# A change to a kernel

A Trainium2 kernel in Tile for eight cores. Each change is traced through the code before it is run; then its result is given, and at the end why.

## The inputs

From the reference program:

~~~python
D_MODEL = 1024
BATCH = 1
SEQ = 2048
DEPTH = 1
N_META = 16
SSM_WIDTH = D_MODEL // 2
SSM_GROUP = 16
SSM_GROUPS = SSM_WIDTH // SSM_GROUP
SSM_STATE = 64
MLSTM_WIDTH = D_MODEL // 2
MLSTM_HEADS = 4
MLSTM_HEAD_DIM = MLSTM_WIDTH // MLSTM_HEADS
MLSTM_CHUNK = 64
QK_CONV = 4
FFN_DIM = 2816
FFN_CONV = 3
NORM_EPS = 1e-6
PAD_LOG_INPUT_GATE = -1e4
IN_WIDTHS = (SSM_WIDTH, MLSTM_WIDTH, MLSTM_WIDTH, MLSTM_WIDTH, MLSTM_WIDTH, MLSTM_HEADS, MLSTM_HEADS, D_MODEL, D_MODEL)
IN_SPLITS = tuple(int(s) for s in np.cumsum(IN_WIDTHS)[:-1])
N_IN = int(sum(IN_WIDTHS))
kernel_name = 'hybrid_s5_mlstm_gated_trunk'
~~~

The reference program's inputs, by name, type and shape, before any split over the cores:

~~~text
x: bfloat16 [1, 2048, 1024]
meta_tokens: bfloat16 [16, 1024]
g_mix_pre: bfloat16 [1, 1024]
g_mix_post: bfloat16 [1, 1024]
w_in: bfloat16 [1, 1024, 4616]
b_gates: bfloat16 [1, 8]
ssm_lambda_re: bfloat16 [1, 32, 64]
ssm_lambda_im: bfloat16 [1, 32, 64]
ssm_b_re: bfloat16 [1, 32, 64, 16]
ssm_b_im: bfloat16 [1, 32, 64, 16]
ssm_c_re: bfloat16 [1, 32, 16, 64]
ssm_c_im: bfloat16 [1, 32, 16, 64]
ssm_d: bfloat16 [1, 32, 16]
ssm_log_dt: bfloat16 [1, 32]
w_ssm_glu: bfloat16 [1, 512, 512]
w_qk_conv: bfloat16 [1, 4, 1024]
b_qk_conv: bfloat16 [1, 1024]
g_head_norm: bfloat16 [1, 512]
w_branch_ssm: bfloat16 [1, 512, 1024]
w_branch_mlstm: bfloat16 [1, 512, 1024]
w_out: bfloat16 [1, 1024, 1024]
g_ffn_pre: bfloat16 [1, 1024]
g_ffn_post: bfloat16 [1, 1024]
w_ffn_gate: bfloat16 [1, 1024, 2816]
w_ffn_up: bfloat16 [1, 1024, 2816]
w_ffn_conv: bfloat16 [1, 3, 2816]
b_ffn_conv: bfloat16 [1, 2816]
w_ffn_down: bfloat16 [1, 2816, 1024]
~~~

## The kernel

This version passes the check below. Parts that the changes do not touch are left out, as marked.

~~~python
import math
from contextlib import ExitStack
import concourse.bass as bass
from concourse import mybir
BF = mybir.dt.bfloat16
F32 = mybir.dt.float32
I32 = mybir.dt.int32
ACT = mybir.ActivationFunctionType
ALU = mybir.AluOpType
AX = mybir.AxisListType
GROUPS = [list(range(8))]
MAGIC = 12582912.0
EPS = 1e-6
TWO_PI = 6.283185
QK_SCALE = 128 ** -0.5
TOK0 = 112
NT = 275
C_TAIL = 129
NTAIL = 258
HALVES = ((0, 130), (130, 128))
def input_shard_spec():
    return {}
def _window(ap, offset, dims):
    return bass.AP(ap.tensor, ap.offset + offset, [list(ap.ap[0])] + [list(d) for d in dims])
def kernel(tc, ins, outs):
    nc = tc.nc
    V, A, G, S, T = nc.vector, nc.scalar, nc.gpsimd, nc.sync, nc.tensor
# ... lines 28 to 31 left out
    persist = tc.tile_pool(name="persist", bufs=1)
    slabs = tc.tile_pool(name="slabs", bufs=8)
    psb = tc.psum_pool(name="psb", bufs=2)
    with persist as pp, slabs as wp, psb as ps:
        def bank(dtype=F32, n=512, name="bank", tag="b"):
            return ps.tile([128, n], dtype, tag=tag, name=name, bufs=4 if tag == "b" else 2)
        def slab(name):
            return wp.tile([128, 4096], BF, tag="slab", name=name)
        def hold(ins, after):
            if after is not None:
                tc.add_manual_dep(ins.ins, after.ins.name, mybir.DependencyInfo(mybir.DependencyClass.Sync, mybir.DependencyReason.DATA), reason="pace")
        def load_cols(src, c0, name, nk=8, n=512, after=None):
            t = slab(name)
            v = t[:, 0:nk * n].rearrange("p (k n) -> p k n", k=nk)
            hold(S.dma_start(out=v, in_=src[:, 0:nk, c0:c0 + n]), after)
            return v
        head_cm = tc.tile_pool(name="head", bufs=1)
        hp = head_cm.__enter__()
        st = rn = hp
        xin = st.tile([128, 4, 1024], BF, tag="early", name="xin")
        x0, x1, x2, gpre = xin[:, 0, :], xin[:, 1, :], xin[0:19, 2, :], xin[:, 3, :]
        xs = [x0, x1, x2]
        wgt = st.tile([128, 8, 8], BF, name="wgt")
        bg = st.tile([128, 8], BF, name="bg")
        cw_st = st.tile([40, 128], BF, name="cw_st")
        w_in = ins["w_in"][0].rearrange("(k p) n -> p k n", p=128)
        A.dma_start(out=x2[0:16, :], in_=ins["meta_tokens"][:, :])
        A.dma_start(out=gpre, in_=ins["g_mix_pre"][0].partition_broadcast(128))
        A.dma_start(out=wgt[:], in_=w_in[:, :, 2560:2568])
# ... lines 61 to 63 left out
        b_st = st.tile([64, 2, 4, 16], BF, name="b_st")
        for i, nm in enumerate(("ssm_b_re", "ssm_b_im")):
            S.dma_start(out=b_st[:, i], in_=ins[nm][0].rearrange("(m s) p h -> s p m h", s=8)[bass.ds(pid, 1), :, :, :].squeeze(0))
        d_st = st.tile([4, 16], BF, name="d_st")
        S.dma_start(out=d_st[:], in_=ins["ssm_d"][0].rearrange("(m s) h -> s m h", s=8)[bass.ds(pid, 1), :, :].squeeze(0))
        wk = load_cols(w_in, 1024, "wk")
        A.dma_start(out=bg[:], in_=ins["b_gates"][0].partition_broadcast(128))
        A.dma_start(out=cw_st[0:32, :], in_=ins["w_qk_conv"][0].rearrange("t (m p) -> (t m) p", p=128))
        ident = pp.tile([128, 128], BF, name="ident")
        identf = pp.tile([128, 128], F32, name="identf")
        onesr = pp.tile([128, 128], F32, name="onesr")
        V.memset(onesr[:], 1.0)
        G.affine_select(out=identf[:], in_=onesr[:], pattern=[[-1, 128]], compare_op=ALU.is_equal, fill=0.0, base=0, channel_multiplier=1)
        V.tensor_copy(ident[:], identf[:])
        triu = hp.tile([128, 128], F32, name="triu")
        G.affine_select(out=triu[:], in_=onesr[:], pattern=[[1, 128]], compare_op=ALU.is_ge, fill=0.0, base=0, channel_multiplier=-1)
        maskn = hp.tile([128, 128], BF, name="maskn")
        V.tensor_scalar(maskn[:], triu[:], 1.0, 1e30, op0=ALU.subtract, op1=ALU.mult)
        onesc = pp.tile([128, 2], F32, name="onesc")
        V.memset(onesc[:], 1.0)
        onesb = pp.tile([128, 1], BF, name="onesb")
        V.memset(onesb[:], 1.0)
        mhalf = pp.tile([128, 4], F32, name="mhalf")
        V.memset(mhalf[:], -0.5)
        m0t = st.tile([128, 8], F32, name="m0t")
        V.memset(m0t[:], 0.0)
        V.memset(m0t[:, 0:1], 1.0)
        m0 = st.tile([128, 1], F32, name="m0")
        V.tensor_copy(m0[:], m0t[:, bass.ds(pidv, 1)])
        m1 = st.tile([128, 1], F32, name="m1")
        V.tensor_scalar(m1[:], m0[:], -1.0, 1.0, op0=ALU.mult, op1=ALU.add)
        selc = hp.tile([96, 32], BF, name="selc")
        for b in range(3):
            V.tensor_copy(selc[32 * b:32 * b + 32, :], identf[32 * b:32 * b + 32, 32 * b:32 * b + 32])
        def rstd_pool(outt, ssq, n, eps):
            p, f = ssq.shape[0], ssq.shape[1]
            G.tensor_scalar(outt, ssq, 1.0 / n, eps, op0=ALU.mult, op1=ALU.add)
            return G.tensor_tensor(outt, outt, mhalf[0:p, 0:f], op=ALU.pow)
        lam_st = st.tile([4, 2, 64], BF, name="lam_st")
        for i, nm in enumerate(("ssm_lambda_re", "ssm_lambda_im")):
            G.dma_start(out=lam_st[:, i, :], in_=ins[nm][0].rearrange("(m s) p -> s m p", s=8)[bass.ds(pidg, 1), :, :].squeeze(0))
        ldt = st.tile([128, 4], BF, name="ldt")
# ... lines 106 to 109 left out
        c_st = st.tile([16, 2, 4, 64], BF, name="c_st")
# ... lines 111 to 113 left out
        fv_st = st.tile([108, 128], BF, name="fv_st")
# ... lines 115 to 119 left out
        gfpost = pp.tile([128, 1024], BF, name="gfpost")
        S.dma_start(out=gfpost[:], in_=ins["g_ffn_post"][0].partition_broadcast(128))
        wv = load_cols(w_in, 1536, "wv")
        lam_d = st.tile([4, 2, 2, 64], BF, name="lam_d")
# ... lines 124 to 127 left out
        lam = st.tile([128, 8], F32, name="lam")
        V.tensor_copy(lam[:], tp[:, 0:8])
        lre, lim = lam[:, 0:4], lam[:, 4:8]
        nl = st.tile([128, 33], F32, name="nl")
        nm_ = st.tile([128, 128], F32, name="nm_")
# ... lines 133 to 135 left out
        ph = st.tile([128, 2], F32, name="ph")
        sg = st.tile([128, 2], F32, name="sg")
# ... lines 138 to 140 left out
        sm = st.tile([128, 24, 4], F32, name="sm")
        def sc(i):
            return sm[:, i, :]
        dt, xx, th, tr, r_, T1, E1, mag, sn, cs, sh, nr, ni, den, zr, zi, t16, T16, r16, tmp, tmp2 = (sc(i) for i in range(21))
        A.activation(dt, ldt[:], ACT.Exp)
        V.tensor_tensor(xx, lre, dt, op=ALU.mult)
        V.tensor_tensor(th, lim, dt, op=ALU.mult)
        V.tensor_scalar(tr, th, 1.0 / (2 * math.pi), None, op0=ALU.mult)
        def frac(dst, src, tmpt, eng=V):
            eng.tensor_scalar(tmpt, src, MAGIC, MAGIC, op0=ALU.add, op1=ALU.subtract)
            eng.tensor_tensor(dst, src, tmpt, op=ALU.subtract)
        frac(tr, tr, r_)
        magr = st.tile([128, 4, 33], F32, name="magr")
        V.tensor_tensor(magr[:], xx.unsqueeze(2).to_broadcast([128, 4, 33]), nl[:].unsqueeze(1).to_broadcast([128, 4, 33]), op=ALU.mult)
        mexp = A.activation(magr[:], magr[:], ACT.Exp)
        A.activation(T1, xx, ACT.Tanh, scale=0.5)
        A.activation(T16, xx, ACT.Tanh, scale=8.0)
        hT = pp.tile([128, 8, 387], BF, name="hT")
        xT = pp.tile([128, 8, 275], BF, name="xT")
        V.memset(hT[:, :, 0:TOK0], 0.0)
        xna = st.tile([128, 3, 1024], BF, tag="xq", name="xna")
        rows = [128, 128, 19]
        hcol = [131, 259, 112]
        for i in range(3):
            r = rows[i]
            xn = xna[0:r, i, :]
            ssq = st.tile([r, 1], F32, tag=f"ssq{i}", name="ssq")
# ... lines 168 to 171 left out
            rs = st.tile([r, 1], F32, tag=f"rs{i}", name="rs")
# ... lines 173 to 183 left out
        pool_after.enter_context(tc.issue_after(g_last.ins))
        V.tensor_scalar(hT[:, :, 128:131], hT[:, :, 128:131], m1[:], None, op0=ALU.mult)
        v_last = V.scalar_tensor_tensor(hT[:, :, 128:131], hT[:, :, 125:128], m0[:], hT[:, :, 128:131], op0=ALU.mult, op1=ALU.add)
        tp = bank(BF, 1024)
        T.transpose(tp[:, 0:40], cw_st[:], ident[0:40, 0:40])
        cwf = hp.tile([128, 40], F32, name="cwf")
        V.tensor_copy(cwf[:], tp[:, 0:40])
        grecv = hp.tile([128, 8, 6], F32, name="grecv")
        krecv = hp.tile([128, 8, NT], BF, name="krecv")
        vrecv = hp.tile([128, 8, 195], BF, name="vrecv")
        qrecv = hp.tile([128, 8, NT], BF, name="qrecv")
        urecv = hp.tile([128, 8, 136], BF, name="urecv")
        ex_cm = tc.collective(replica_groups=GROUPS, shared_outs=[grecv[:], krecv[:], vrecv[:], qrecv[:], urecv[:]], sems=5)
        ex1 = ex_cm.__enter__()
        def exchange(cc, i, dst, src, pattern, **kw):
            inc = cc.remote_dma_broadcast_einops(dst, src, remote_sem=cc.sems[i], rearrange=pattern, **kw)
            cc.wait_inc(cc.sems[i], inc, acquire=[dst])
        gps = bank()
        tokc = [0, 131, 259]
# ... lines 203 to 205 left out
        gt = st.tile([128, 3, 8], F32, name="gt")
        V.tensor_tensor(gt[:], gps[:, 0:24].rearrange("p (i g) -> p i g", i=3), bg[:].unsqueeze(1).to_broadcast([128, 3, 8]), op=ALU.add)
        gsend = hp.tile([128, 4, 2, 3, 2], F32, name="gsend")
        fpre = gt[:, :, 4:8]
        ga_ = st.tile([128, 3, 4], F32, name="ga_")
        V.scalar_tensor_tensor(ga_[:], fpre, -1.0, fpre, op0=ALU.mult, op1=ALU.max)
        A.activation(ga_[:], ga_[:], ACT.Exp, scale=-1.0)
        with tc.issue_after(mexp.ins):
            ln = A.activation(ga_[:], ga_[:], ACT.Ln, bias=1.0)
        lf = st.tile([128, 3, 4], F32, name="lf")
        V.scalar_tensor_tensor(lf[:], fpre, 0.0, ga_[:], op0=ALU.min, op1=ALU.subtract)
        pm = st.tile([128, 1], F32, name="pm")
        G.affine_select(out=pm[:], in_=onesc[:, 0:1], pattern=[[0, 1]], compare_op=ALU.is_ge, fill=0.0, base=-112, channel_multiplier=1)
        pmb = st.tile([128, 1], F32, name="pmb")
        V.tensor_scalar(pmb[:], pm[:], 1.0, 1e4, op0=ALU.subtract, op1=ALU.mult)
        V.tensor_scalar(lf[:, 0, :], lf[:, 0, :], pm[:], None, op0=ALU.mult)
        V.tensor_scalar(gt[:, 0, 0:4], gt[:, 0, 0:4], pm[:], pmb[:], op0=ALU.mult, op1=ALU.add)
        for d in range(2):
            V.tensor_copy(gsend[:, :, d, :, 0], gt[:, :, 0:4].rearrange("p i h -> p h i"))
            V.tensor_copy(gsend[:, :, d, :, 1], lf[:].rearrange("p i h -> p h i"))
        exchange(ex1, 0, grecv[:], gsend[:].rearrange("p h d i g -> p (h d) (i g)"), "R p S c -> S p R c")
        after = ExitStack()
        for last in (a_last, v_last, g_last):
            after.enter_context(tc.issue_after(last.ins))
        tp = bank(BF, 1024, tag="s")
        c_d = st.tile([16, 2, 4, 2, 64], BF, name="c_d")
        for i in range(2):
            V.tensor_copy(c_d[:, i], c_st[:, i].unsqueeze(2).to_broadcast([16, 4, 2, 64]))
        d_rep = st.tile([4, 16, 8], BF, name="d_rep")
        V.tensor_copy(d_rep[:], d_st[:].unsqueeze(2).to_broadcast([4, 16, 8]))
        T.transpose(tp[:, 8:12], d_rep[:].rearrange("m h j -> m (h j)"), ident[0:4, 0:4])
        for i in range(2):
            for m in range(4):
                c0 = 64 + 64 * i + 16 * m
                T.transpose(tp[:, c0:c0 + 16], c_d[:, i, m].rearrange("h d p -> h (d p)"), ident[0:16, 0:16])
        dv = st.tile([128, 4], F32, name="dv")
        V.tensor_copy(dv[:], tp[:, 8:12])
        cc = st.tile([128, 2, 4, 16], F32, name="cc")
        V.tensor_copy(cc[:].rearrange("p i m h -> p (i m h)"), tp[:, 64:192])
        dup = st.tile([64, 2, 64], BF, name="dup")
        V.tensor_copy(dup[:], identf[0:64, 0:64].unsqueeze(1).to_broadcast([64, 2, 64]))
        bps = bank(tag="s")
        T.matmul(bps[:, 0:128], dup[:].rearrange("p d q -> p (d q)"), b_st[:].rearrange("p i m h -> p (i m h)"), start=True, stop=True)
        bb = st.tile([128, 2, 4, 16], F32, name="bb")
        V.tensor_copy(bb[:].rearrange("p i m h -> p (i m h)"), bps[:, 0:128])
        bre, bim = bb[:, 0], bb[:, 1]
        ang = st.tile([128, 4, 33], F32, name="ang")
        V.tensor_tensor(ang[:], tr.unsqueeze(2).to_broadcast([128, 4, 33]), nl[:].unsqueeze(1).to_broadcast([128, 4, 33]), op=ALU.mult)
        AB = st.tile([128, 2, 4, 33], F32, name="AB")
        ABt = st.tile([128, 2, 132], F32, name="ABt")
        ABf = AB[:].rearrange("p i m n -> p i (m n)")
        V.tensor_tensor(ABf, ang[:].rearrange("p m n -> p (m n)").unsqueeze(1).to_broadcast([128, 2, 132]), ph[:].unsqueeze(2).to_broadcast([128, 2, 132]), op=ALU.add)
        frac(ABf, ABf, ABt[:])
        V.tensor_scalar(t16, tr, 16.0, None, op0=ALU.mult)
        frac(t16, t16, r_)
        angm = st.tile([128, 4, 128], F32, tag="z1", name="angm")
        angt = st.tile([128, 4, 128], F32, tag="z2", name="angt")
        G.tensor_tensor(angm[:], t16.unsqueeze(2).to_broadcast([128, 4, 128]), nm_[:].unsqueeze(1).to_broadcast([128, 4, 128]), op=ALU.mult)
        frac(angm[:], angm[:], angt[:], G)
        tsin_ = hp.tile([128, 4, 128], F32, name="tsin")
        tcos_ = hp.tile([128, 4, 128], F32, name="tcos")
        after.close()
        for i in range(3):
# ... lines 269 to 271 left out
            for k in range(8):
                T.transpose(tpv[:, k, 0:r], xs[i][:, 128 * k:128 * k + 128], ident[0:r, 0:r])
            A.activation(xT[:, :, hcol[i] - 112:hcol[i] - 112 + r], tpv[:, :, 0:r], ACT.Copy)
        V.tensor_scalar(xT[:, :, 16:19], xT[:, :, 16:19], m1[:], None, op0=ALU.mult)
        V.scalar_tensor_tensor(xT[:, :, 16:19], xT[:, :, 13:16], m0[:], xT[:, :, 16:19], op0=ALU.mult, op1=ALU.add)
        tp = bank(BF, 1024, tag="f")
        T.transpose(tp[:, 0:108], fv_st[:], ident[0:108, 0:108])
        fcw = pp.tile([128, 108], F32, name="fcw")
# ... lines 280 to 283 left out
        def conv_silu(w, ch0, send, steps=None):
            first = None
            for h in range(4):
                b = bank()
                for k in range(8):
                    mm = pin(T.matmul(b[:, 0:278], w[:, k, 128 * h:128 * h + 128], hT[:, k, TOK0 - 3:TOK0 - 3 + 278], start=(k == 0), stop=(k == 7)))
                    first = first or mm
                m = ch0 + h
                acc = st.tile([128, NT], F32, tag="acc", bufs=2, name="acc")
                A.activation(acc[:], b[:, 0:NT], ACT.Identity, bias=cwf[:, 32 + m:33 + m], scale=cwf[:, m:m + 1])
                for tap in range(1, 4):
                    V.scalar_tensor_tensor(acc[:], b[:, tap:tap + NT], cwf[:, 8 * tap + m:8 * tap + m + 1], acc[:], op0=ALU.mult, op1=ALU.add)
                si = A.activation(send[:, 2 * h, :], acc[:], ACT.Silu)
                silus.append(si)
                si = A.activation(send[:, 2 * h + 1, :], acc[:], ACT.Silu)
                if steps is not None:
                    next(steps, None)
            return first, si
        ksend = hp.tile([128, 8, NT], BF, tag="qks", name="ksend")
        with tc.issue_after(ln.ins):
            first, ksilu = conv_silu(wk, 4, ksend)
        wq = load_cols(w_in, 512, "wq", after=first)
        after = ExitStack()
        for last in (silus[0], v_last):
            after.enter_context(tc.issue_after(last.ins))
        A.activation(sn, tr, ACT.Sin, scale=TWO_PI)
        A.activation(sh, tr, ACT.Sin, scale=TWO_PI / 2)
        A.activation(ABf, ABf, ACT.Sin, scale=TWO_PI)
# ... lines 312 to 316 left out
        for i in range(2):
            V.tensor_tensor(AB[:, i], AB[:, i], magr[:], op=ALU.mult)
        A0, B0 = AB[:, 0, :, 0:17], AB[:, 1, :, 0:17]
        A1, B1 = AB[:, 0, :, 17:33], AB[:, 1, :, 17:33]
        ccs = st.tile([128, 2, 4, 16], F32, name="ccs")
        V.tensor_scalar(ccs[:], cc[:], sg[:, 0:1], None, op0=ALU.mult)
        after.close()
        prods = []
        def outer(name, b1, q1, b2, q2, n, n0, op, eng, full=False):
            t = st.tile([128, 4, 2, 16, 8], BF, name=name)
            ta = st.tile([128, 4, 16, n], BF, tag=f"outa{n}", name="ta")
            tb = st.tile([128, 4, 16, n], BF, tag=f"outb{n}", name="tb")
            sh_ = [128, 4, 16, n]
            eng.tensor_tensor(ta[:], b1.unsqueeze(3).to_broadcast(sh_), q1.unsqueeze(2).to_broadcast(sh_), op=ALU.mult)
            prods.append(eng.tensor_tensor(tb[:], b2.unsqueeze(3).to_broadcast(sh_), q2.unsqueeze(2).to_broadcast(sh_), op=ALU.mult))
            for hf in range(2):
                s0 = n0 + 8 * hf
                V.tensor_tensor(t[:, :, hf], ta[:, :, :, s0:s0 + 8], tb[:, :, :, s0:s0 + 8], op=op)
            if not full:
                return t
            tf = st.tile([128, 4, 16, 16], BF, name=name + "f")
            V.tensor_tensor(tf[:], ta[:, :, :, 0:16], tb[:, :, :, 0:16], op=op)
            return t, tf
        Gs = outer("Gs", cc[:, 0], B0, cc[:, 1], A0, 17, 1, ALU.subtract, G)
        with tc.issue_after(prods[-1].ins):
            exchange(ex1, 1, krecv[:], ksend[:], "R p S c -> S p R c")
        vsend = hp.tile([128, 8, 3, 65], BF, name="vsend")
        G.memset(vsend[:, :, :, 64:65], 1.0)
        for i in range(3):
            b = bank()
            for k in range(8):
                mm = pin(T.matmul(b[:, 0:512], hT[:, k, tokc[i]:tokc[i] + 128], wv[:, k, :], start=(k == 0), stop=(k == 7)))
                if i == k == 0:
                    wu = load_cols(w_in, 0, "wu", after=mm)
            A.activation(vsend[:, :, i, 0:64], b[:].rearrange("p (s d) -> p s d", s=8), ACT.Copy)
        exchange(ex1, 2, vrecv[:], vsend[:].rearrange("p s i d -> p s (i d)"), "R p S c -> S p R c")
        with tc.issue_after(ex1.triggers[-1].ins):
            GL, Gt = outer("GL", ccs[:, 0], A0, ccs[:, 1], B0, 17, 1, ALU.add, G, full=True)
        ex = rn.tile([128, 4, 17], F32, name="ex")
        Wl = rn.tile([128, 17], F32, name="Wl")
        Ms = rn.tile([96, 128], BF, name="Ms")
        G.memset(Ms[:], 0.0)
        def scans():
            gr = grecv[:].rearrange("p r (i g) -> p r i g", g=2)
            Lf = rn.tile([128, 17], F32, name="Lf")
            Wi = rn.tile([128, 17], F32, name="Wi")
            V.tensor_copy(Lf[:, 0:1], gr[:, 0, 0:1, 1])
            V.tensor_copy(Lf[:, 1:17].rearrange("p (r i) -> p r i", r=8), gr[:, :, 1:3, 1])
            V.tensor_copy(Wi[:, 0:1], gr[:, 0, 0:1, 0])
            V.tensor_copy(Wi[:, 1:17].rearrange("p (r i) -> p r i", r=8), gr[:, :, 1:3, 0])
            Lex = rn.tile([128, 17], F32, name="Lex")
            V.memset(Lex[:, 0:1], 0.0)
            V.tensor_tensor_scan(Lex[:, 1:17], onesr[:, 0:16], Lf[:, 0:16], 0.0, op0=ALU.mult, op1=ALU.add)
            gb = bank(tag="s")
            fps, wtp, cmp_, mpp, mbp, mtp = gb[:, 0:17], gb[0:17, 32:160], gb[0:1, 160:177], gb[0:17, 192:193], gb[:, 200:218], gb[:, 224:241]
            pin(T.matmul(fps, triu[:], Lf[:], start=True, stop=False))
            pin(T.matmul(fps, onesr[:], Lex[:], start=False, stop=True))
            yield
            Fc = rn.tile([128, 17], F32, name="Fc")
            V.tensor_copy(Fc[:], fps)
            Wc = rn.tile([128, 17], F32, name="Wc")
            V.tensor_tensor(Wc[:], Wi[:], Fc[:], op=ALU.subtract)
            pin(T.transpose(wtp, Wc[:], identf[:]))
            yield
            cm = rn.tile([17, 128], F32, name="cm")
            V.tensor_tensor_scan(cm[:], onesr[0:17, :], wtp, 0.0, op0=ALU.mult, op1=ALU.max)
            pin(T.matmul(cmp_, cm[:, 127:128], identf[0:17, 0:17], start=True, stop=True))
            yield
            Mr = rn.tile([1, 18], F32, name="Mr")
            V.memset(Mr[:, 0:1], 0.0)
            V.tensor_tensor_scan(Mr[:, 1:18], onesr[0:1, 0:17], cmp_, 0.0, op0=ALU.mult, op1=ALU.max)
            pin(T.matmul(mpp, Mr[:, 0:17], onesr[0:1, 0:1], start=True, stop=True))
            pin(T.matmul(mbp, onesr[0:1, :], Mr[:, :], start=True, stop=True))
            yield
            Mt = rn.tile([17, 128], F32, name="Mt")
            mpc = rn.tile([17, 1], F32, name="mpc")
            V.tensor_copy(mpc[:], mpp)
            V.tensor_scalar(Mt[:], cm[:], mpc[:], -1.0, op0=ALU.max, op1=ALU.mult)
            pin(T.transpose(mtp, Mt[:], identf[0:17, 0:17]))
            yield
            mr1 = rn.tile([17, 128], F32, name="mr1")
            V.tensor_copy(Ms[0:17, :], Mt[:])
            V.tensor_tensor(mr1[:], Mt[:], Ms[0:17, :], op=ALU.subtract)
            V.tensor_copy(Ms[32:49, :], mr1[:])
            mr2 = rn.tile([17, 128], F32, name="mr2")
            V.tensor_tensor(mr2[:], mr1[:], Ms[32:49, :], op=ALU.subtract)
            V.tensor_copy(Ms[64:81, :], mr2[:])
            Mb = rn.tile([128, 18], F32, name="Mb")
            V.tensor_copy(Mb[:], mbp)
            nMt = rn.tile([128, 17], F32, name="nMt")
            V.tensor_copy(nMt[:], mtp)
            V.tensor_scalar(Wl[:], Wc[:], math.log(QK_SCALE), None, op0=ALU.add)
            V.tensor_tensor(ex[:, 0], Wl[:], Mb[:, 1:18], op=ALU.subtract)
            V.tensor_tensor(ex[:, 1], Mb[:, 0:17], Mb[:, 1:18], op=ALU.subtract)
            V.tensor_tensor(ex[:, 2], nMt[:], Mb[:, 0:17], op=ALU.add)
            V.tensor_tensor(ex[:, 3], nMt[:], Fc[:], op=ALU.subtract)
            yield
        steps = scans()
        next(steps)
        qsend = hp.tile([128, 8, NT], BF, tag="xq", name="qsend")
        first, qsilu = conv_silu(wq, 0, qsend, steps)
        wo = load_cols(w_in, 2048, "wo", after=first)
        wgg = []
        exchange(ex1, 3, qrecv[:], qsend[:], "R p S c -> S p R c")
        usend = hp.tile([128, 8, 4, 34], BF, name="usend")
        for m in range(4):
            b = bank()
            for k in range(8):
                mm = pin(T.matmul(b[:, 0:NT], wu[:, k, 128 * m:128 * m + 128], hT[:, k, TOK0:TOK0 + NT], start=(k == 0), stop=(k == 7)))
                if m == k == 0:
                    wgg.append(load_cols(w_in, 2568, "wgg", after=mm))
            A.activation(usend[:, :, m, 0:2], b[:, 0:16].rearrange("p (c j) -> p j c", j=8), ACT.Copy)
            A.activation(usend[:, :, m, 2:34], b[:, 19:275].rearrange("p (c j) -> p j c", j=8), ACT.Copy)
            next(steps, None)
        exchange(ex1, 4, urecv[:], usend[:].rearrange("p j m c -> p j (m c)"), "R (S a) j c -> S (a j) R c")
        ex_cm.__exit__(None, None, None)
        after = ExitStack()
        after.enter_context(tc.issue_after(v_last.ins))
        V.tensor_scalar(tmp, T1, -1.0, 1.0, op0=ALU.mult, op1=ALU.add)
        V.reciprocal(tmp, tmp)
        V.scalar_tensor_tensor(E1, T1, 2.0, tmp, op0=ALU.mult, op1=ALU.mult)
        V.tensor_scalar(mag, E1, 1.0, None, op0=ALU.add)
        V.tensor_scalar(tmp, T16, -1.0, 1.0, op0=ALU.mult, op1=ALU.add)
        V.reciprocal(tmp, tmp)
        V.scalar_tensor_tensor(r16, T16, 1.0, tmp, op0=ALU.add, op1=ALU.mult)
        V.tensor_tensor(tmp, sh, sh, op=ALU.mult)
        V.tensor_scalar(cs, tmp, -2.0, 1.0, op0=ALU.mult, op1=ALU.add)
        V.tensor_tensor(nr, E1, cs, op=ALU.mult)
        V.scalar_tensor_tensor(nr, tmp, -2.0, nr, op0=ALU.mult, op1=ALU.add)
        V.tensor_tensor(ni, mag, sn, op=ALU.mult)
        V.tensor_tensor(den, lre, lre, op=ALU.mult)
        V.tensor_tensor(tmp, lim, lim, op=ALU.mult)
        V.tensor_tensor(den, den, tmp, op=ALU.add)
        V.reciprocal(den, den)
        V.tensor_tensor(zr, nr, lre, op=ALU.mult)
        V.tensor_tensor(tmp, ni, lim, op=ALU.mult)
        V.tensor_tensor(zr, zr, tmp, op=ALU.add)
        V.tensor_tensor(zr, zr, den, op=ALU.mult)
        V.tensor_tensor(zi, ni, lre, op=ALU.mult)
        V.tensor_tensor(tmp, nr, lim, op=ALU.mult)
        V.tensor_tensor(zi, zi, tmp, op=ALU.subtract)
        V.tensor_tensor(zi, zi, den, op=ALU.mult)
        bbr = st.tile([128, 4, 16], F32, name="bbr")
        bbi = st.tile([128, 4, 16], F32, name="bbi")
        t64 = st.tile([128, 4, 16], F32, name="t64")
        def bz(z):
            return z.unsqueeze(2).to_broadcast([128, 4, 16])
        V.tensor_tensor(bbr[:], bre, bz(zr), op=ALU.mult)
        V.tensor_tensor(t64[:], bim, bz(zi), op=ALU.mult)
        V.tensor_tensor(bbr[:], bbr[:], t64[:], op=ALU.subtract)
        V.tensor_tensor(bbi[:], bim, bz(zr), op=ALU.mult)
        V.tensor_tensor(t64[:], bre, bz(zi), op=ALU.mult)
        V.tensor_tensor(bbi[:], bbi[:], t64[:], op=ALU.add)
        after.close()
        so = pp.tile([128, 4, NTAIL], BF, name="so")
        sga = pp.tile([128, 8, NTAIL], BF, name="sga")
        sgb = pp.tile([128, 8, NTAIL], BF, name="sgb")
# ... lines 474 to 495 left out
        fl = filler()
        def fill(n):
            for _ in range(n):
                next(fl, None)
        with tc.issue_after(qsilu.ins), tc.issue_after(lsin.ins):
            A.activation(ex[:], ex[:], ACT.Exp)
        def vch(c):
            r, i = (0, 0) if c == 0 else ((c - 1) // 2, 1 + (c - 1) % 2)
            return vrecv[:, r, 65 * i:65 * i + 65]
        kmeta = rn.tile([128, 128], BF, name="kmeta")
        qmeta = rn.tile([128, 128], BF, name="qmeta")
        G.memset(kmeta[:, 0:112], 0.0)
        G.memset(qmeta[:, 0:112], 0.0)
        V.tensor_copy(kmeta[:, 112:128], krecv[:, 0, 0:16])
        def qkch(t, meta, c):
            if c == 0:
                return meta[:]
            r, i = (c - 1) // 2, (c - 1) % 2
            return t[:, r, 19 + 128 * i:147 + 128 * i]
        kw = rn.tile([128, 16, 128], BF, tag="zk", bufs=2, name="kw")
        Cst = rn.tile([128, 17, 65], F32, name="Cst")
        Cbf = rn.tile([128, 17, 65], BF, name="Cbf")
        Dm = rn.tile([128, 17, 128], BF, tag="zk", bufs=2, name="Dm")
        Pm = Dm
        hb = rn.tile([128, 17, 64], BF, name="hb")
        Uc = rn.tile([128, 4, 258], BF, name="Uc")
        def k_weighted(g0):
            b = bank(BF, 1024)
            for c in range(g0, g0 + 8):
                pin(T.transpose(b[:, 128 * (c - g0):128 * (c - g0) + 128], qkch(krecv, kmeta, c), ident[:]))
            V.tensor_tensor(kw[:, g0:g0 + 8, :], b[:].rearrange("p (c e) -> p c e", c=8), ex[:, 0, g0:g0 + 8].unsqueeze(2).to_broadcast([128, 8, 128]), op=ALU.mult)
        def decay(g0):
            n = min(4, 17 - g0)
            b = bank()
            for c in range(g0, g0 + n):
                o = b[:, 128 * (c - g0):128 * (c - g0) + 128]
                pin(T.matmul(o, selc[:, c:c + 1].to_broadcast([96, 128]), Ms[:], start=True, stop=False))
                pin(T.matmul(o, ident[:], maskn[:], start=False, stop=True))
            for c in range(g0, g0 + n):
                with tc.issue_after(qsilu.ins), tc.issue_after(lsin.ins):
                    A.activation(Dm[:, c, :], b[:, 128 * (c - g0):128 * (c - g0) + 128], ACT.Exp, bias=Wl[:, c:c + 1])
        def state(g0):
            n = min(6, 16 - g0)
            b = bank()
            for c in range(g0, g0 + n):
                pin(T.matmul(b[:, 65 * (c - g0):65 * (c - g0) + 65], kw[:, c, :], vch(c), start=True, stop=True))
            for c in range(g0, g0 + n):
                src = b[:, 65 * (c - g0):65 * (c - g0) + 65]
                if c == 0:
                    V.tensor_copy(Cst[:, 1], src)
                else:
                    V.scalar_tensor_tensor(Cst[:, c + 1], Cst[:, c], ex[:, 1, c:c + 1], src, op0=ALU.mult, op1=ALU.add)
            A.activation(Cbf[:, g0 + 1:g0 + n + 1], Cst[:, g0 + 1:g0 + n + 1], ACT.Copy)
        def scores(g0):
            n = min(4, 17 - g0)
            b2 = bank()
            for c in range(g0, g0 + n):
                pin(T.matmul(b2[:, 128 * (c - g0):128 * (c - g0) + 128], qkch(krecv, kmeta, c), qkch(qrecv, qmeta, c), start=True, stop=True))
            V.tensor_tensor(Pm[:, g0:g0 + n, :], b2[:, 0:128 * n].rearrange("p (c t) -> p c t", c=n), Dm[:, g0:g0 + n, :], op=ALU.mult)
        def outputs(g0):
            n = min(6, 17 - g0)
            bn = bank()
            bi = bank()
            for c in range(g0, g0 + n):
                pin(T.matmul(bn[:, 65 * (c - g0):65 * (c - g0) + 65], Pm[:, c, :], vch(c), start=True, stop=True))
                if c > 0:
                    pin(T.matmul(bi[:, 65 * (c - g0):65 * (c - g0) + 65], qkch(qrecv, qmeta, c), Cbf[:, c, :], start=True, stop=True))
            num = rn.tile([128, 6, 65], F32, tag="num", bufs=2, name="num")
            f = 1 if g0 == 0 else 0
            if f:
                V.tensor_copy(num[:, 0, :], bn[:, 0:65])
            for c in range(g0 + f, g0 + n):
                A.activation(num[:, c - g0, :], bi[:, 65 * (c - g0):65 * (c - g0) + 65], ACT.Copy, scale=ex[:, 2, c:c + 1])
            V.tensor_tensor(num[:, f:n, :], num[:, f:n, :], bn[:, 65 * f:65 * n].rearrange("p (c d) -> p c d", d=65), op=ALU.add)
            dn = rn.tile([128, 6], F32, tag="dn", bufs=2, name="dn")
            V.scalar_tensor_tensor(dn[:, 0:n], num[:, 0:n, 64], -1.0, num[:, 0:n, 64], op0=ALU.mult, op1=ALU.max)
            V.tensor_tensor(dn[:, 0:n], dn[:, 0:n], ex[:, 3, g0:g0 + n], op=ALU.max)
            V.reciprocal(dn[:, 0:n], dn[:, 0:n])
            V.tensor_tensor(hb[:, g0:g0 + n, :], num[:, 0:n, 0:64], dn[:, 0:n].unsqueeze(2).to_broadcast([128, n, 64]), op=ALU.mult)
        z1 = rn.tile([128, 4, 128], F32, tag="z1", name="z1")
        z2 = rn.tile([128, 4, 128], F32, tag="z2", name="z2")
        Yc = rn.tile([128, 4, 128], BF, name="Yc")
        Ys = rn.tile([128, 4, 128], BF, name="Ys")
        ylin = rn.tile([128, 258, 4], BF, name="ylin")
        def ssm_in():
            ur = urecv[:].rearrange("p r (m c) -> p r m c", m=4)
            V.tensor_copy(Uc[:, :, 0:2], ur[:, 0, :, 0:2])
            for m in range(4):
                V.tensor_copy(Uc[:, m, 2:258].rearrange("p (r c) -> p r c", r=8), ur[:, :, m, 2:34])
            pa = bank()
            pb = bank()
            for (pt, W) in ((pa, WA), (pb, WB)):
                for m in range(4):
                    o = pt[:, 128 * m:128 * m + 128]
                    pin(T.matmul(o, W[:, m, 0, :], Uc[:, m, 0:256:2], start=True, stop=False))
                    pin(T.matmul(o, W[:, m, 1, :], Uc[:, m, 1:257:2], start=False, stop=True))
            V.tensor_tensor(z1[:], pa[:].rearrange("p (m c) -> p m c", m=4), tcos, op=ALU.mult)
            V.tensor_tensor(z2[:], pb[:].rearrange("p (m c) -> p m c", m=4), tsin, op=ALU.mult)
            V.tensor_tensor(z1[:], z1[:], z2[:], op=ALU.add)
            for m in range(4):
                V.tensor_tensor_scan(z2[:, m, :], r16[:, m:m + 1].to_broadcast([128, 128]), z1[:, m, :], 0.0, op0=ALU.mult, op1=ALU.add)
            V.tensor_tensor(Yc[:], z2[:], tcos, op=ALU.mult)
            V.tensor_tensor(Ys[:], z2[:], tsin, op=ALU.mult)
        def ssm_out(ms):
            for m in ms:
                b = bank()
                lo, hi = b[:, 0:129], b[:, 129:258]
                pin(T.matmul(lo, T00[:, m], Uc[:, m, 0:258:2], start=True, stop=False))
                T.matmul(lo[:, 1:129], GL[:, m, 0].rearrange("p h t -> p (h t)"), Yc[:, m], start=False, stop=False)
                T.matmul(lo[:, 1:129], Gs[:, m, 0].rearrange("p h t -> p (h t)"), Ys[:, m], start=False, stop=True)
                T.matmul(hi, T10[:, m], Uc[:, m, 0:258:2], start=True, stop=False)
                T.matmul(hi, T00[:, m], Uc[:, m, 1:258:2], start=False, stop=False)
                T.matmul(hi[:, 1:129], GL[:, m, 1].rearrange("p h t -> p (h t)"), Yc[:, m], start=False, stop=False)
                pin(T.matmul(hi[:, 1:129], Gs[:, m, 1].rearrange("p h t -> p (h t)"), Ys[:, m], start=False, stop=True))
                A.activation(ylin[:, :, m].rearrange("p (c f) -> p f c", f=2), b[:, 0:258].rearrange("p (f c) -> p f c", f=2), ACT.Copy)
        fill(3)
        k_weighted(0)
        decay(0)
        k_weighted(8)
        decay(4)
        fill(1)
        state(0)
        state(6)
        state(12)
        Wt = outer("Wt", bbr[:], A1, bbi[:], B1, 16, 0, ALU.add, V)
        WA = hp.tile([128, 4, 2, 128], BF, name="WA")
        WB = hp.tile([128, 4, 2, 128], BF, name="WB")
        wps = bank(BF, 1024, tag="s")
        for m in range(4):
            for jh in range(2):
                i = 2 * m + jh
                T.transpose(wps[:, 128 * i:128 * i + 128], Wt[:, m, jh].rearrange("p h j -> p (h j)"), ident[:])
        wv4 = wps[:].rearrange("p (m j q) -> p m j q", m=4, j=2)
        A.activation(WA[:], wv4, ACT.Copy)
        A.activation(WB[:, :, :, 0:64], wv4[:, :, :, 64:128], ACT.Copy)
        A.activation(WB[:, :, :, 64:128], wv4[:, :, :, 0:64], ACT.Copy)
        Zb = st.tile([128, 4, 8, 16, 8], BF, tag="early", name="Zb")
        G.memset(Zb[:], 0.0)
        for (lo, src) in ((0, bbr), (64, bbi)):
            zz = Zb[lo:lo + 64]
            dst = bass.AP(zz.tensor, zz.offset, [list(zz.ap[0]), [1024, 4], [129, 8], [8, 16]])
            V.tensor_copy(dst, src[lo:lo + 64].unsqueeze(2).to_broadcast([64, 4, 8, 16]))
        T00 = hp.tile([128, 4, 128], BF, name="T00")
        T10 = hp.tile([128, 4, 128], BF, name="T10")
        for m in range(4):
# ... lines 641 to 643 left out
            for j in range(8):
                lz = Zb[:, m, j].rearrange("p h j -> p (h j)")
                T.matmul(k0[:, :, j:8], lz, Gt[:, m, :, 0:8 - j], start=(j == 0), stop=(j == 7))
            for j in range(8):
                lz = Zb[:, m, j].rearrange("p h j -> p (h j)")
                T.matmul(k1[:], lz, Gt[:, m, :, 8 - j:16 - j], start=(j == 0), stop=(j == 7))
            V.scalar_tensor_tensor(T00[:, m], identf[:], dv[:, m:m + 1], kb[:, 0:128], op0=ALU.mult, op1=ALU.add)
            A.activation(T10[:, m], kb[:, 128:256], ACT.Copy)
        V.tensor_copy(qmeta[:, 112:128], qrecv[:, 0, 0:16])
        fill(2)
        scores(0)
        decay(8)
        scores(4)
        decay(12)
        fill(1)
        scores(8)
        outputs(0)
        decay(16)
        fill(1)
        scores(12)
        scores(16)
        outputs(6)
        fill(1)
        outputs(12)
        ssm_in()
        fill(5)
        ssm_out(range(0, 2))
        fill(1)
        ssm_out(range(2, 4))
        fill(20)
        wglu, wa, wb = wbr
        pool_after.close()
        hrecv = pp.tile([128, 8, 192], BF, name="hrecv")
        yrecv = pp.tile([128, 8, 132], BF, name="yrecv")
# ... lines 678 to 680 left out
        exchange(ex2, 1, yrecv[:], _window(ylin[:], 4, [[128, 8], [1, 132]]), "R (a t) S c -> S (R a) t c", sizes={"t": 8})
        ex_cm.__exit__(None, None, None)
        head_cm.__exit__(None, None, None)
        tail_cm = tc.tile_pool(name="tail", bufs=1, reuse_waits="tile")
        tl = tail_cm.__enter__()
        def rsqrt_v(y, x):
            p, f = x.shape[0], x.shape[1]
            t = tl.tile([128, 16], F32, tag="rsq_t", bufs=2, name="rsq_t")[0:p, 0:f]
            V.tensor_scalar(t.bitcast(I32), x.bitcast(I32), 1, None, op0=ALU.logical_shift_right)
            V.tensor_scalar(y.bitcast(I32), t.bitcast(I32), -1.0, 1597463007.0, op0=ALU.mult, op1=ALU.add)
            for _ in range(3):
                V.tensor_tensor(t, y, y, op=ALU.mult)
                V.tensor_tensor(t, t, x, op=ALU.mult)
                V.tensor_scalar(t, t, -0.5, 1.5, op0=ALU.mult, op1=ALU.add)
                V.tensor_tensor(y, y, t, op=ALU.mult)
        hsq = tl.tile([128, 8, 192], BF, name="hsq")
        V.tensor_tensor(hsq[:], hrecv[:], hrecv[:], op=ALU.mult)
        hs2 = tl.tile([128, 4, 192], BF, name="hs2")
        V.tensor_tensor(hs2[:], hsq[:, 0::2, :], hsq[:, 1::2, :], op=ALU.add)
        hss = tl.tile([128, 12], F32, name="hss")
        V.tensor_reduce(hss[:], hs2[:].rearrange("p h (i d) -> p (h i) d", d=64), axis=AX.X, op=ALU.add)
        hrs = tl.tile([128, 12], F32, name="hrs")
        V.tensor_scalar(hss[:], hss[:], 1.0 / 128, EPS, op0=ALU.mult, op1=ALU.add)
        rsqrt_v(hrs[:], hss[:])
        yb = tl.tile([128, 4, NTAIL], BF, name="yb")
        hrv = hrs[:].rearrange("p (h i) -> p h i", i=3)
        for i in (1, 0, 2):
# ... lines 708 to 710 left out
            for h in range(4):
                dg = tl.tile([128, 128], BF, tag="dg", bufs=4, name="dg")
                V.tensor_scalar(dg[lo:128, 0:n], ident[lo:128, lo:128], hrv[lo:128, h, i:i + 1], None, op0=ALU.mult)
                for d in range(2):
                    T.matmul(b[64 * d:64 * d + 64, n * h:n * h + n], hrecv[lo:128, 2 * h + d, 64 * i:64 * i + 64], dg[lo:128, 0:n], start=True, stop=True,
                             **({"tile_position": (96, 64 * d)} if i == 0 else {}))
            if i == 0:
# ... lines 718 to 721 left out
        ya = tl.tile([128, 4, 264], BF, name="ya")
# ... lines 723 to 725 left out
        ya2 = tl.tile([128, 4, NTAIL], BF, name="ya2")
        for m in range(4):
# ... lines 728 to 733 left out
            th_ = tl.tile([128, NTAIL], BF, tag="th", bufs=2, name="th_")
            A.activation(th_[:], b[:, 0:NTAIL], ACT.Tanh, scale=0.5)
            V.scalar_tensor_tensor(ya2[:, m, :], th_[:], 1.0, ya[:, m, 6:264], op0=ALU.add, op1=ALU.mult)
        mg = tl.tile([128, 8, NTAIL], BF, name="mg")
        yg = tl.tile([128, 8, NTAIL], BF, name="yg")
        ysq = tl.tile([128, 8, NTAIL], BF, name="ysq")
        h1 = tl.tile([128, 8, NTAIL], BF, name="h1")
        h1g = tl.tile([128, 8, NTAIL], BF, name="h1g")
        h2T = tl.tile([128, 8, NTAIL], BF, name="h2T")
        MG = ((0, 3), (3, 3), (6, 2))
        def row_rstd(src, c0, n, eps, name):
# ... lines 745 to 752 left out
            sv = tl.tile([128, 2], F32, tag="rr_s", bufs=2, name="rr_s")
# ... lines 754 to 759 left out
            r = tl.tile([128, 130], BF, tag="rr_r", bufs=2, name=name)
            V.tensor_copy(r[:, 0:n], rb[:, 0:n])
            return r[:, 0:n]
        def merge(c0, n):
            for m0_, nm in MG:
# ... lines 765 to 770 left out
                t1 = tl.tile([128, 3, 130], BF, tag="mg1", bufs=2, name="t1")
                t2 = tl.tile([128, 3, 130], BF, tag="mg2", bufs=2, name="t2")
# ... lines 773 to 775 left out
        def outproj(c0, n):
            for m0_, nm in MG:
                b = bank(tag="s")
                for i in range(nm):
                    m = m0_ + i
                    for k in range(8):
                        T.matmul(b[:, n * i:n * i + n], wout[m // 4][:, k, 128 * (m % 4):128 * (m % 4) + 128], mg[:, k, c0:c0 + n], start=(k == 0), stop=(k == 7))
                A.activation(ysq[:, m0_:m0_ + nm, c0:c0 + n], b[:, 0:nm * n].rearrange("p (m t) -> p m t", m=nm), ACT.Square)
                for i in range(nm):
                    m = m0_ + i
                    A.activation(yg[:, m, c0:c0 + n], b[:, n * i:n * i + n], ACT.Copy, scale=gpostc[:, m:m + 1])
# ... lines 787 to 806 left out
        act = tl.tile([128, 22, 256], BF, name="act")
# ... lines 808 to 810 left out
        def ffn_w(m):
            while len(fw) <= m // 4:
                c0 = 512 * len(fw)
                n = min(512, 2816 - c0)
                fw.append((load_cols(wg_d, c0, "wgs", n=n), load_cols(wu_d, c0, "wus", n=n)))
            return fw[m // 4]
        def ffn(m, c0, n):
# ... lines 818 to 829 left out
            cv = tl.tile([128, 256], F32, tag="cv", bufs=2, name="cv")
# ... lines 831 to 833 left out
            ge = tl.tile([128, 256], BF, tag="ge", bufs=2, name="ge")
# ... lines 835 to 841 left out
        for tt in range(2):
# ... lines 843 to 845 left out
            t = tl.tile([128, 1024], BF, name=f"h1t{tt}")
# ... lines 847 to 859 left out
        gats = [tl.tile([128, 8, 1024], BF, name=f"gat{tt}") for tt in range(2)]
# ... lines 861 to 863 left out
        for tt in range(2):
# ... lines 865 to 868 left out
            sq = tl.tile([128, 1024], BF, tag="sqt", bufs=2, name="sqf")
            ss = tl.tile([128, 4], F32, tag="sst", bufs=3, name="ssf")
# ... lines 871 to 874 left out
            fin = tl.tile([128, 1024], BF, tag="fin", name="fin", bufs=2)
            fo = tl.tile([128, 1024], BF, tag="fo", bufs=2, name="fo")
# ... lines 877 to 891 left out
~~~

## The check

Each version is built for the chip and then run in the instruction-level simulator with its race detector on. The run must end, and the outputs must be finite and agree with the reference within bounds. A version can fail by a data race, a semaphore race, a deadlock, NaN or inf, wrong values, a read of memory that it has not written, or a refusal by the build. The simulator fills memory that was never written with NaN and refuses most reads of bytes that still belong to an earlier tile. Tile gives a tile its slot at its first write; tiles of one tag take their slots in the order in which the code first writes them, while other ready work may be reordered; a deadlock over slots is found when the kernel is built.

## Change 1, to the kernel above

~~~diff
--- before.py
+++ after.py
@@ -228,7 +228,7 @@
         for last in (a_last, v_last, g_last):
             after.enter_context(tc.issue_after(last.ins))
         tp = bank(BF, 1024, tag="s")
-        c_d = st.tile([16, 2, 4, 2, 64], BF, name="c_d")
+        c_d = st.tile([16, 2, 4, 2, 64], BF, tag="cu", name="c_d")
         for i in range(2):
             V.tensor_copy(c_d[:, i], c_st[:, i].unsqueeze(2).to_broadcast([16, 4, 2, 64]))
         d_rep = st.tile([4, 16, 8], BF, name="d_rep")
@@ -252,7 +252,7 @@
         ang = st.tile([128, 4, 33], F32, name="ang")
         V.tensor_tensor(ang[:], tr.unsqueeze(2).to_broadcast([128, 4, 33]), nl[:].unsqueeze(1).to_broadcast([128, 4, 33]), op=ALU.mult)
         AB = st.tile([128, 2, 4, 33], F32, name="AB")
-        ABt = st.tile([128, 2, 132], F32, name="ABt")
+        ABt = st.tile([128, 2, 132], F32, tag="ay", name="ABt")
         ABf = AB[:].rearrange("p i m n -> p i (m n)")
         V.tensor_tensor(ABf, ang[:].rearrange("p m n -> p (m n)").unsqueeze(1).to_broadcast([128, 2, 132]), ph[:].unsqueeze(2).to_broadcast([128, 2, 132]), op=ALU.add)
         frac(ABf, ABf, ABt[:])
@@ -292,16 +292,16 @@
                 acc = st.tile([128, NT], F32, tag="acc", bufs=2, name="acc")
                 A.activation(acc[:], b[:, 0:NT], ACT.Identity, bias=cwf[:, 32 + m:33 + m], scale=cwf[:, m:m + 1])
                 for tap in range(1, 4):
-                    V.scalar_tensor_tensor(acc[:], b[:, tap:tap + NT], cwf[:, 8 * tap + m:8 * tap + m + 1], acc[:], op0=ALU.mult, op1=ALU.add)
+                    vs = V.scalar_tensor_tensor(acc[:], b[:, tap:tap + NT], cwf[:, 8 * tap + m:8 * tap + m + 1], acc[:], op0=ALU.mult, op1=ALU.add)
                 si = A.activation(send[:, 2 * h, :], acc[:], ACT.Silu)
                 silus.append(si)
                 si = A.activation(send[:, 2 * h + 1, :], acc[:], ACT.Silu)
-                if steps is not None:
+                if steps is not None and h > 0:
                     next(steps, None)
-            return first, si
+            return first, si, vs
         ksend = hp.tile([128, 8, NT], BF, tag="qks", name="ksend")
         with tc.issue_after(ln.ins):
-            first, ksilu = conv_silu(wk, 4, ksend)
+            first, ksilu, kconv = conv_silu(wk, 4, ksend)
         wq = load_cols(w_in, 512, "wq", after=first)
         after = ExitStack()
         for last in (silus[0], v_last):
@@ -322,22 +322,20 @@
         V.tensor_scalar(ccs[:], cc[:], sg[:, 0:1], None, op0=ALU.mult)
         after.close()
         prods = []
-        def outer(name, b1, q1, b2, q2, n, n0, op, eng, full=False):
-            t = st.tile([128, 4, 2, 16, 8], BF, name=name)
-            ta = st.tile([128, 4, 16, n], BF, tag=f"outa{n}", name="ta")
-            tb = st.tile([128, 4, 16, n], BF, tag=f"outb{n}", name="tb")
+        def products(b1, q1, b2, q2, n, eng, tag):
             sh_ = [128, 4, 16, n]
+            ta = st.tile(sh_, BF, name="ta" + tag)
+            tb = st.tile(sh_, BF, name="tb" + tag)
             eng.tensor_tensor(ta[:], b1.unsqueeze(3).to_broadcast(sh_), q1.unsqueeze(2).to_broadcast(sh_), op=ALU.mult)
             prods.append(eng.tensor_tensor(tb[:], b2.unsqueeze(3).to_broadcast(sh_), q2.unsqueeze(2).to_broadcast(sh_), op=ALU.mult))
+            return ta, tb
+        def blocks(name, ta, tb, n0, op):
+            t = st.tile([128, 4, 2, 16, 8], BF, name=name)
             for hf in range(2):
                 s0 = n0 + 8 * hf
                 V.tensor_tensor(t[:, :, hf], ta[:, :, :, s0:s0 + 8], tb[:, :, :, s0:s0 + 8], op=op)
-            if not full:
-                return t
-            tf = st.tile([128, 4, 16, 16], BF, name=name + "f")
-            V.tensor_tensor(tf[:], ta[:, :, :, 0:16], tb[:, :, :, 0:16], op=op)
-            return t, tf
-        Gs = outer("Gs", cc[:, 0], B0, cc[:, 1], A0, 17, 1, ALU.subtract, G)
+            return t
+        pGs = products(cc[:, 0], B0, cc[:, 1], A0, 17, G, "s")
         with tc.issue_after(prods[-1].ins):
             exchange(ex1, 1, krecv[:], ksend[:], "R p S c -> S p R c")
         vsend = hp.tile([128, 8, 3, 65], BF, name="vsend")
@@ -351,7 +349,7 @@
             A.activation(vsend[:, :, i, 0:64], b[:].rearrange("p (s d) -> p s d", s=8), ACT.Copy)
         exchange(ex1, 2, vrecv[:], vsend[:].rearrange("p s i d -> p s (i d)"), "R p S c -> S p R c")
         with tc.issue_after(ex1.triggers[-1].ins):
-            GL, Gt = outer("GL", ccs[:, 0], A0, ccs[:, 1], B0, 17, 1, ALU.add, G, full=True)
+            pGL = products(ccs[:, 0], A0, ccs[:, 1], B0, 17, G, "l")
         ex = rn.tile([128, 4, 17], F32, name="ex")
         Wl = rn.tile([128, 17], F32, name="Wl")
         Ms = rn.tile([96, 128], BF, name="Ms")
@@ -378,7 +376,7 @@
             V.tensor_tensor(Wc[:], Wi[:], Fc[:], op=ALU.subtract)
             pin(T.transpose(wtp, Wc[:], identf[:]))
             yield
-            cm = rn.tile([17, 128], F32, name="cm")
+            cm = rn.tile([17, 128], F32, tag="cm", name="cm")
             V.tensor_tensor_scan(cm[:], onesr[0:17, :], wtp, 0.0, op0=ALU.mult, op1=ALU.max)
             pin(T.matmul(cmp_, cm[:, 127:128], identf[0:17, 0:17], start=True, stop=True))
             yield
@@ -398,7 +396,7 @@
             V.tensor_copy(Ms[0:17, :], Mt[:])
             V.tensor_tensor(mr1[:], Mt[:], Ms[0:17, :], op=ALU.subtract)
             V.tensor_copy(Ms[32:49, :], mr1[:])
-            mr2 = rn.tile([17, 128], F32, name="mr2")
+            mr2 = rn.tile([17, 128], F32, tag="cm", name="mr2")
             V.tensor_tensor(mr2[:], mr1[:], Ms[32:49, :], op=ALU.subtract)
             V.tensor_copy(Ms[64:81, :], mr2[:])
             Mb = rn.tile([128, 18], F32, name="Mb")
@@ -412,9 +410,8 @@
             V.tensor_tensor(ex[:, 3], nMt[:], Fc[:], op=ALU.subtract)
             yield
         steps = scans()
-        next(steps)
         qsend = hp.tile([128, 8, NT], BF, tag="xq", name="qsend")
-        first, qsilu = conv_silu(wq, 0, qsend, steps)
+        first, qsilu, qconv = conv_silu(wq, 0, qsend, steps)
         wo = load_cols(w_in, 2048, "wo", after=first)
         wgg = []
         exchange(ex1, 3, qrecv[:], qsend[:], "R p S c -> S p R c")
@@ -506,7 +503,7 @@
         qmeta = rn.tile([128, 128], BF, name="qmeta")
         G.memset(kmeta[:, 0:112], 0.0)
         G.memset(qmeta[:, 0:112], 0.0)
-        V.tensor_copy(kmeta[:, 112:128], krecv[:, 0, 0:16])
+        A.activation(kmeta[:, 112:128], krecv[:, 0, 0:16], ACT.Copy)
         def qkch(t, meta, c):
             if c == 0:
                 return meta[:]
@@ -518,7 +515,7 @@
         Dm = rn.tile([128, 17, 128], BF, tag="zk", bufs=2, name="Dm")
         Pm = Dm
         hb = rn.tile([128, 17, 64], BF, name="hb")
-        Uc = rn.tile([128, 4, 258], BF, name="Uc")
+        Uc = rn.tile([128, 4, 258], BF, tag="cu", name="Uc")
         def k_weighted(g0):
             b = bank(BF, 1024)
             for c in range(g0, g0 + 8):
@@ -575,7 +572,7 @@
         z1 = rn.tile([128, 4, 128], F32, tag="z1", name="z1")
         z2 = rn.tile([128, 4, 128], F32, tag="z2", name="z2")
         Yc = rn.tile([128, 4, 128], BF, name="Yc")
-        Ys = rn.tile([128, 4, 128], BF, name="Ys")
+        Ys = rn.tile([128, 4, 128], BF, tag="ay", name="Ys")
         ylin = rn.tile([128, 258, 4], BF, name="ylin")
         def ssm_in():
             ur = urecv[:].rearrange("p r (m c) -> p r m c", m=4)
@@ -608,16 +605,27 @@
                 T.matmul(hi[:, 1:129], GL[:, m, 1].rearrange("p h t -> p (h t)"), Yc[:, m], start=False, stop=False)
                 pin(T.matmul(hi[:, 1:129], Gs[:, m, 1].rearrange("p h t -> p (h t)"), Ys[:, m], start=False, stop=True))
                 A.activation(ylin[:, :, m].rearrange("p (c f) -> p f c", f=2), b[:, 0:258].rearrange("p (f c) -> p f c", f=2), ACT.Copy)
-        fill(3)
         k_weighted(0)
+        k_weighted(8)
         decay(0)
-        k_weighted(8)
         decay(4)
-        fill(1)
+        fill(2)
         state(0)
         state(6)
         state(12)
-        Wt = outer("Wt", bbr[:], A1, bbi[:], B1, 16, 0, ALU.add, V)
+        fill(1)
+        scores(0)
+        scores(4)
+        with tc.issue_after(qconv.ins):
+            pW = products(bbr[:], A1, bbi[:], B1, 16, V, "w")
+            Wt = blocks("Wt", *pW, 0, ALU.add)
+            Gt = st.tile([128, 4, 16, 16], BF, name="Gt")
+            V.tensor_tensor(Gt[:], pGL[0][:, :, :, 0:16], pGL[1][:, :, :, 0:16], op=ALU.add)
+            GL = blocks("GL", *pGL, 1, ALU.add)
+            Gs = blocks("Gs", *pGs, 1, ALU.subtract)
+        decay(8)
+        scores(8)
+        fill(1)
         WA = hp.tile([128, 4, 2, 128], BF, name="WA")
         WB = hp.tile([128, 4, 2, 128], BF, name="WB")
         wps = bank(BF, 1024, tag="s")
@@ -649,26 +657,19 @@
                 T.matmul(k1[:], lz, Gt[:, m, :, 8 - j:16 - j], start=(j == 0), stop=(j == 7))
             V.scalar_tensor_tensor(T00[:, m], identf[:], dv[:, m:m + 1], kb[:, 0:128], op0=ALU.mult, op1=ALU.add)
             A.activation(T10[:, m], kb[:, 128:256], ACT.Copy)
-        V.tensor_copy(qmeta[:, 112:128], qrecv[:, 0, 0:16])
-        fill(2)
-        scores(0)
-        decay(8)
-        scores(4)
+        A.activation(qmeta[:, 112:128], qrecv[:, 0, 0:16], ACT.Copy)
         decay(12)
+        scores(12)
+        decay(16)
+        scores(16)
+        ssm_in()
+        outputs(0)
         fill(1)
-        scores(8)
-        outputs(0)
-        decay(16)
-        fill(1)
-        scores(12)
-        scores(16)
         outputs(6)
         fill(1)
         outputs(12)
-        ssm_in()
-        fill(5)
+        fill(1)
         ssm_out(range(0, 2))
-        fill(1)
         ssm_out(range(2, 4))
         fill(20)
         wglu, wa, wb = wbr
~~~

### Trace

1. The diff, in order.
- `c_d` gets tag "cu"; a later hunk gives `Uc` the same tag, bufs=1.
- `ABt` gets tag "ay", later shared with `Ys`.
- `conv_silu` also returns `vs`; the step is skipped at h=0; the callers unpack three values.
- `outer` is split into `products` (tiles tas, tbs, tal, tbl, taw, tbw) and `blocks`.
- `cm` and `mr2` share tag "cm".
- The early `next(steps)` is removed.
- The `kmeta` tail copy moves from VectorE to ScalarE.
- The main sequence is reordered: `k_weighted(8)` earlier, `scores(0)`, `scores(4)` and `scores(8)` before WA, Zb and T00; `Wt`, `Gt`, `GL`, `Gs` built after `scores(4)`.
- The `qmeta` tail copy moves to ScalarE, in its old place after the T00 loop; `ssm_in` goes before `outputs(0)`; the fill counts change.

2. Tag "cu". `c_d` is 2·4·2·64 bf16 = 2048 bytes, `Uc` is 4·258 bf16 = 2064 bytes. `c_d` is last read by the eight transposes `T.transpose(tp[:, c0:c0 + 16], c_d[:, i, m]...)`, issued well before the first write of `Uc` in `ssm_in`. No `c_d` read follows that write, so the release is reachable and Tile makes the writer wait. Closed.

3. Tag "ay". `ABt` is 264 fp32 = 1056 bytes, and its only use is `frac(ABf, ABf, ABt[:])`. `Ys` is 512 bf16 = 1024 bytes, first written at the end of `ssm_in`. Closed by that last use.

4. Tag "cm". Is `cm` still needed when `mr2` is first written? Its readers are the `cmp_` matmul and `V.tensor_scalar(Mt[:], cm[:], mpc[:], ...)`. Then come the `mtp` transpose, the yield, `mr1`, and only then `V.tensor_tensor(mr2[:], mr1[:], Ms[32:49, :], ...)`. `Mt` is a separate tile, so nothing behind `mr2` needs `cm`. Closed.

5. Does `scans` still finish? It has yields after fps, wtp, cmp_, mpp/mbp, mtp, and at its end: six. The calls are now three in `conv_silu` (h=1,2,3) and four in the usend loop, seven in all. The sixth call, at m=2, completes `ex`, `Wl` and `Ms`. Before it was nine calls for six yields. The consumers `k_weighted` and `decay` come after the usend loop, so all three tiles are written first.

6. `products` and `blocks`. For pGs, `cc[:, 0].unsqueeze(3)` broadcasts to [128,4,16,17], and `B0.unsqueeze(2)` matches. `blocks` with n0=1 reads columns 1..8 and 9..16 of 17; with n0=0 for "w", 0..7 and 8..15 of 16. `Gt` reads 0..15. The signs are kept: Gs subtract, GL add, Gt add. GpSimd writes tas, tbs, tal, tbl in SBUF only, which is legal. The old `Gs` and `GL` shared outa17/outb17; now each pair has its own tiles, so pGL's writes need not wait for the later reads of pGs. Closed.

7. Space. Added: two tiles of 4·16·17·2 = 2176 bytes, 4352 bytes. Removed by sharing: about 2048, 1024 and 512 bytes. Net growth is below 1 KiB; the total cannot be formed from the printed lines.

8. `issue_after(qconv.ins)`. `qconv` is the last VectorE tap of the q convolution, traced earlier. The edge goes forward in program order from an earlier instruction, so it forms no cycle. `bbr` and `bbi` are written before, under `v_last`.

9. `kmeta`. `G.memset(kmeta[:, 0:112], 0.0)` and the ScalarE Copy into 112:128 both stand before `k_weighted(0)`. The source `krecv` sits in SBUF behind `wait_inc`, and ScalarE may read and write SBUF. The first reader sees 128 written columns.

10. `Dm` under the new order. `decay(0)`, `decay(4)` precede `scores(0)`, `scores(4)`; `decay(8)` precedes `scores(8)`; 12 and 16 likewise. Each `Pm` group is therefore multiplied onto a written `Dm` group. `outputs(0)` reads groups 0..5, `outputs(12)` 12..16; all scores come first. `kw` and `Dm` have the two slots of "zk".

11. `qmeta`, by the same test. Who writes its 128 columns before the first read? `G.memset(qmeta[:, 0:112], 0.0)` covers 0..111. Columns 112..127 are written only by `A.activation(qmeta[:, 112:128], qrecv[:, 0, 0:16], ACT.Copy)`, after the T00 loop. `scores(0)` now stands before `decay(8)` and WA. Its first trip, c=0, calls `qkch(qrecv, qmeta, c)`, which for c == 0 gives `return meta[:]`, all 128 columns, as the moving operand of `T.matmul(b2[:, 0:128], kmeta, qmeta, ...)`. Trips c=1..3 read `qrecv` and are fine.

12. Could something order the copy ahead of this read? Tile takes dependencies from the traced order: the read is recorded first, so the later copy becomes a write after a read and waits for the matmul. It cannot supply the data. In the old order the VectorE copy stood before `scores(0)`. `qmeta` has its own name and no shared tag, with no other printed writer; the filler body is left out, but nothing printed hands it this tile.

13. What does the read give? Sixteen columns per partition that this tile never wrote. As columns of the moving operand they fill score columns t = 112..127 of chunk 0, which are the 16 meta tokens. If filled with NaN they pass through `Pm[:, 0, 112:128]`, into rows 112..127 of `bn[:, 0:65]` in `outputs(0)`, and into `hb`. Multiplying by `Dm` does not remove a NaN.

14. The rest. `ssm_in` before `outputs(0)` finds WA, WB and r16 written. `GL`, `Gs`, `Gt` and `Wt` exist before T00 and `ssm_out`. Fill totals fall from 35 to 27 calls; whether 27 exhaust the filler is in partly left-out lines and is not decided here.

15. Forecast. The tag sharing, generator count and split products close by printed lines. The read of `qmeta[:, 112:128]` in the first trip of `scores(0)` precedes its only writer on every schedule. It is expected to surface first as a read of memory never written, with NaN as its downstream form.

Verdict before the run: it reads memory that it has not written, or goes out of bounds (chance of passing: 4 in 100).

### Result

The version read memory that it had not written, or went out of bounds.

~~~text
concourse.bass_interp.WorkerFailure: Worker process crashed during simulation: 2 (exit code 1), 3 (exit code 1), 4 (exit code 1), 5 (exit code 1), 6 (exit code 1), 7 (exit code 1), 8 (exit code 1)
Worker 2 raised RuntimeError: Attempt to read data for sbuf tensor qmeta_731 (id: 118) accessed memory that's partially uninitialized
(The other workers' errors are in this exception's `raised`, and on stderr.)
~~~

## Trying a fix

Step 11 found this fault: `qmeta_731` in worker 2's message is the tile `qmeta`, "partially uninitialized" in columns 112:128 when `scores(0)` reads it. The tail copy has to stand before `scores(0)`; `kmeta` already has its tail before `k_weighted(0)`.

~~~diff
--- before.py
+++ after.py
@@ -615,4 +615,5 @@
         state(12)
         fill(1)
+        A.activation(qmeta[:, 112:128], qrecv[:, 0, 0:16], ACT.Copy)
         scores(0)
         scores(4)
@@ -658,5 +659,4 @@
             V.scalar_tensor_tensor(T00[:, m], identf[:], dv[:, m:m + 1], kb[:, 0:128], op0=ALU.mult, op1=ALU.add)
             A.activation(T10[:, m], kb[:, 128:256], ACT.Copy)
-        A.activation(qmeta[:, 112:128], qrecv[:, 0, 0:16], ACT.Copy)
         decay(12)
         scores(12)
~~~

The memset and the moved copy now write all 128 columns before the first matmul on `qmeta`, and the copy waits for `qrecv` through its `acquire`. No tile, slot or count is added, and the kernel already built. What remains is a fault hidden behind the first read: the 27 filler calls if the left-out filler needs more. That they suffice looks likely. Chance of passing: 88 in 100.

The patched version passed the check.

The run confirms the read fault is gone and showed no second one; the patched version was not run on a chip. The patch cures the fault: `scores(0)` now has its missing columns. It keeps the early scores and the copy on ScalarE, and gives up the copy's place behind the `T00` loop. Moving `scores(0)` behind the old copy should also mend it (not run), but would give up its early place.

## Why change 1 failed

A read needs an earlier write in code order, because Tile takes dependencies from that order. Before the change, `V.tensor_copy(qmeta[:, 112:128], qrecv[:, 0, 0:16])` stood before `scores(0)`; the change put `scores(0)` ahead of the `T00` loop and left the copy behind that loop.

A chip would be harmed too (not run): the matmul would take whatever bytes stand in those columns, and the scores of the meta tokens in chunk 0 would be wrong.

The trace in hindsight. Steps 11 and 12 decided it, and they hold. The fill count of step 14 recounts: the old arguments 3, 1, 2, 1, 1, 1, 5, 1, 20 sum to 35, and the new ones, 2, 1, 1, 1, 1, 1, 20, sum to 27. The six yields and seven calls of step 5 also recount. The patched version passed, which settles for the simulator the doubt on the shorter fill, whose sufficiency step 14 left to omitted lines.

To carry over. When phases are reordered, check every tile that is written in pieces: each piece's writer must still stand before the first read that covers that piece, here the `meta[:]` branch taken only at c=0.
